# A change to a kernel

A Trainium2 kernel in raw Bass. Each change is traced through the code before it is run; then its result is given, and at the end why.

## The inputs

From the reference program:

~~~python
D_MODEL = 1024
BATCH = 1
SEQ = 128
DEPTH = 4
DEC_BATCH = 1
DEC_SEQ = 256
PAST_LEN = 128
GRID_W = 64
N_MIXERS = 3
N_ATTN_LAYERS = (DEPTH + 2) // 3
N_POOL_LAYERS = (DEPTH + 1) // 3
N_RET_LAYERS = DEPTH // 3
HEAD_DIM = 128
N_HEADS = D_MODEL // HEAD_DIM
N_KV_HEADS = 2
Q_BLOCK = 128
ROPE_THETA = 10000.0
POOL_WINDOWS = (2, 4, 8, 16)
POOL_GROUP = D_MODEL // 4
RET_HEADS = 8
RET_DK = D_MODEL // RET_HEADS
RET_DV = 2 * RET_DK
RET_CHUNK = 128
N_GROUPS = 4
EXPERTS_PER_GROUP = 4
N_EXPERTS = N_GROUPS * EXPERTS_PER_GROUP
D_EXPERT = 256
TOP_K_IN_GROUP = 2
EPS = 1e-6
kernel_name = 'hybrid_diffusion_trunk_step'
~~~

The reference program's inputs, by name, type and shape:

~~~text
x_prompt: float32 [1, 128, 1024]
x_sample: float32 [1, 256, 1024]
cache_k: float32 [1, 2, 128, 2, 128]
cache_v: float32 [1, 2, 128, 2, 128]
state_ret: float32 [1, 1, 2, 8, 128, 256]
c: float32 [1, 1024]
c_ctx: float32 [1024]
norm1: float32 [4, 1024]
norm2: float32 [4, 1024]
w_ada: float32 [4, 1024, 6144]
b_ada: float32 [4, 6144]
attn_w_qkv: float32 [2, 1024, 1536]
attn_q_norm: float32 [2, 128]
attn_k_norm: float32 [2, 128]
attn_w_o: float32 [2, 1024, 1024]
pool_w: float32 [1, 4, 256, 256]
pool_scale: float32 [1, 1024]
ret_w_in: float32 [1, 1024, 6144]
ret_decay_logit: float32 [1, 2, 8]
ret_norm: float32 [1, 2048]
ret_w_out: float32 [1, 2048, 1024]
moe_w_router_g: float32 [4, 1024, 4]
moe_b_router_g: float32 [4, 4]
moe_w_router_e: float32 [4, 1024, 16]
moe_b_router_e: float32 [4, 16]
moe_w_gate: float32 [4, 16, 1024, 256]
moe_w_up: float32 [4, 16, 1024, 256]
moe_w_down: float32 [4, 16, 256, 1024]
norm_f: float32 [1024]
~~~

## The kernel

This version passes the check below. Parts that the changes do not touch are left out, as marked.

~~~python
from contextlib import ExitStack
import numpy as np
D = 1024
KD = D // 128
SEQ, DEC, PAST = 128, 256, 128
TILES = (SEQ + DEC) // 128
T = TILES * 128
COND = (0, 1, 1)
DEPTH = 4
HEADS, KV, HD = 8, 2, 128
NQKV = (HEADS + 2 * KV) * HD
NQK = HEADS + KV
RH, RK, RV = 8, 128, 256
GROUPS, PER = 4, 4
EXPERTS = GROUPS * PER
# ... lines 16 to 21 left out
QUADS = 6
UNITS = 4 * QUADS
STEPS = (T - CAP + SUB - 1) // SUB
EPS = 1e-6
ADA_N = 384
# ... lines 27 to 32 left out
def shape_constants():
    p = np.arange(128, dtype=np.float32)
    ident = np.eye(128, dtype=np.float32)
# ... lines 36 to 52 left out
    scale = np.float32(RK ** -0.5)
# ... lines 54 to 57 left out
    inv = np.float32(10000.0) ** (-np.arange(nf, dtype=np.float32) / np.float32(nf))
# ... lines 59 to 63 left out
    def less_mean(n, win):
        s = np.arange(n)
        lo, hi = np.clip(s - win // 2, 0, n), np.clip(s + win - win // 2, 0, n)
# ... lines 67 to 80 left out
def build_trunk(nc, A, O, depth=DEPTH):
# ... lines 82 to 84 left out
    ALU, ACT, AX = mybir.AluOpType, mybir.ActivationFunctionType, mybir.AxisListType
    ds = bass.ds
    PE, V, S, G = nc.tensor, nc.vector, nc.scalar, nc.gpsimd
    size = lambda shape: 4 * int(np.prod(shape))
    top = [-(-nc.sbuf_base // 64) * 64]
    def place(name, shape, dt=F, at=None):
# ... lines 91 to 98 left out
    panel = [keep(f"panel{i}", [KD, 512]) for i in range(4)]
# ... lines 100 to 102 left out
    dn2_at = dn_at + 2 * size([2, D])
# ... lines 104 to 134 left out
    def region(*items, start=base):
        out, at = [], start
        for name, shape, *dt in items:
            t, at = place(name, shape, *(dt or [F]), at=at)
            out.append(t)
        assert at <= nc.sbuf_usable_end, (at, nc.sbuf_usable_end)
        return out, at
    (xs_in, hT), mix0 = region(("x_scaled_in", [TILES, D]), ("hT", [KD, T]))
    (xs_mid,), _ = region(("x_scaled_mid", [TILES, D]), start=mix0 + size([NQKV]))
    def x_scaled(n, t):
        return xs_in[:, (0, 2, 1)[t], :] if n % 2 == 0 else xs_mid[:, t, :]
    (qkv, kT, ckv, rope), att0 = region(
# ... lines 147 to 153 stand in the diff
    (sqv, ropet), _ = region(("qk_sq", [NQK * HD]), ("rope_t", [NQK * HD]), start=dn2_at)
    (oT, qT), _ = region(("oT", [HEADS, T]), ("qT", [HEADS, T]))
    (pool_m,), _ = region(("pool_table", [4, 2 * SPAN]), start=mix0 + 2 * size([TILES, D]))
    (yTo, rMT), dn_end = region(("yT_odd", [RH, T]), ("ret_mask", [RH, 128]), start=dn2_at)
    assert dn_end <= dn2_at + 2 * size([2, D])
    (rqT, rkT), tmp_end = region(("ret_qT", [T]), ("ret_kT", [T]), start=tmp_at)
    assert tmp_end <= tmp_at + size([2, 512])
    (rqkv, rg, rkd, rqf, rqb, rST, rs0, rs1, rso, rof, kret), _ = region(
# ... lines 162 to 164 left out
        ("ret_o", [TILES, RV]), ("k_ret_sb", [6 * 128 + 2]), start=mix0)
    (rsm,), _ = region(("ret_small", [192]), start=small_at)
    rq, rk, rv = rqkv[:, :, 0:RK], rqkv[:, :, RK:2 * RK], rqkv[:, :, 2 * RK:512]
    (rnorm, rdf, rdb), dn_end = region(("ret_gain", [RH, RV]), ("ret_dec_f", [RH, 128]), ("ret_dec_b", [RH, 128]),
                                       start=dn_at)
    assert dn_end <= dn_at + 2 * size([2, D])
    (yTe,), _ = region(("yT_even", [RH, T]))
# ... lines 172 to 175 left out
    (hlo, hhi), _ = region(("h_lo", [TILES, D], R), ("h_hi", [TILES, D], R), start=mix0)
    (silu, act, actT), small_end = region(("silu", [FE]), ("act", [FE]), ("actT", [2, SLOTS]), start=small_at)
    assert small_end <= small_at + size([3 * FE])
    (gdiff, grow), _ = region(("gate_difference", [D]), ("gate_of_slot", [D]), start=gate_at)
# ... lines 180 to 182 left out
    (ofin,), _ = region(("y_final", [TILES, D]), start=mix0)
# ... lines 184 to 188 left out
    ident, tri, iota = kb[:, 0:128], kb[:, 128:256], kb[:, 256:384]
    sel = kb[:, 384:386]
    tie = kb[:, 386:390]
    at = 390
    caps, at = kb[:, at:at + QUADS - 1], at + QUADS - 1
    hpow, quad, at = kb[:, at:at + 32], kb[:, at + 32:at + 64], at + 64
    steps, at = kb[:, at:at + STEPS], at + STEPS
    lower, at = kb[:, at:at + EXPERTS * EXPERTS].rearrange("p (a b) -> p a b", a=EXPERTS), at + EXPERTS * EXPERTS
    unit_first, at = kb[:, at:at + UNITS], at + UNITS
    slot0, past0, at = kb[:, at:at + EXPERTS], kb[:, at + EXPERTS:at + 2 * EXPERTS], at + 2 * EXPERTS
    in_cap, in_sub = kb[:, at:at + 1], kb[:, at + 1:at + 2]
    biasT = vT[:, 96:288]
    ps = [nc.alloc_psum_tensor(f"bank{i}", [128, 512], F) for i in range(8)]
    sems = {}
    def sem(name):
        if name not in sems:
            sems[name] = nc.alloc_semaphore(name)
        return sems[name]
# ... lines 207 to 210 left out
    WOVEN = STATIC_ADA - 5
    STACKS = ((0, 2), (2, FIRST_ADA), (FIRST_ADA, WIDE_P), (WIDE_P, 2 * WIDE_P), (2 * WIDE_P, WOVEN), (WOVEN, STATIC_ADA))
    woven = ((15, 16), (17, 18), (19,), (20, 21), (22,), (23,), (24,), (25,))
    first_panel = {}
    prj_base = {}
# ... lines 216 to 219 left out
        prj_base[l] = prj
# ... lines 221 to 230 left out
    LATE = [i for i in range(4) if i != first_panel["mix", 1] % 2]
    def released(s):
# ... lines 233 to 236 left out
            return sem("proj_done"), prj_base[l] + TILES * (i + 1)
        if kind == "pool":
            return sem("proj_done"), prj_base[l] + 2 * TILES
# ... lines 240 to 243 left out
        return sem("proj_done"), prj_base[l] + TILES * (i // 2 + 1)
    def panel_landed(eng, s, i=0, per=0):
        eng.wait_ge(sem(f"panel_landed{s % 2}"), 48 * (s // 2 + 1) + i * (48 * per // 2))
    ada_w = A["w_ada"].rearrange("l (k p) n -> l p k n", p=128)
    qkv_w = A["attn_w_qkv"].rearrange("l (k p) n -> l p k n", p=128)
# ... lines 249 to 259 left out
    def squares(n, t, low=False):
        done = TILES * n + TILES * (n // 2)
        if n % 2 == 0:
            return done + t + 1
        if n // 2 % 3 == 1:
            return done + t + 1 + (0 if low else TILES)
        return done + 2 * t + (1 if low else 2)
# ... lines 267 to 280 left out
            self.n, self.base = self.kept + times * self.per, 0
    block = nc.Block()
    ctx = ExitStack()
    ctx.enter_context(block)
    def load_panel(sp, s, src_of, i=0, per=0):
        dst = panel[s % 2]
# ... lines 287 to 292 stand in the diff
            if l < 3:
                return lambda d: [(d[:, KD // 2 * half:KD // 2 * (half + 1), :],
# ... lines 295 to 301 stand in the diff
            pw = A["pool_w"][a].rearrange("g (c p) n -> p (g c) n", p=128)
            return lambda d: [(d[:, :, 0:256], pw)]
        if kind == "rout":
            return lambda d: [(d[:, :, :], rout_w[0, :, (i % 2) * 8:(i % 2) * 8 + 8, (i // 2) * 512:(i // 2) * 512 + 512])]
        raise ValueError(kind)
    def ret_qkv_source(h):
# ... lines 308 to 319 left out
    def load_down(sp, l, e, slot, landed):
        sp.dma_start(dn_ring[slot][:], at_e(dn_w, l, e).rearrange("p (c n) -> p c n", n=D)).then_inc(sem(landed), 16)
# ... lines 322 to 331 left out
    def _(sp):
        def load_ada(idx):
# ... lines 334 to 337 left out
            for (d, a), by in zip(parts, (16, 32)):
                sp.dma_start(d, a).then_inc(sem(f"panel_landed{idx}" if idx < 2 else f"ada_landed{(idx - 2) % 3}"), by)
# ... lines 340 to 346 left out
        def load_gates(l):
            sp.wait_ge(sem("gate_rows_stored"), 16 * (l - 1))
            for into, v, name in ((gate_bc, 0, "mixer_gate_landed"), (moe_gate, 1, "moe_gate_landed")):
                sp.dma_start(into[:], gate_rows[v:v + 1].broadcast_to([128, 2, D])).then_inc(sem(name), 16)
# ... lines 351 to 488 left out
        sp.wait_ge(sem("cache_stored"), 32 * ((depth + 2) // 3))
        atleast(sp, "state_stored", 16 * RH)
    QKV_BANKS = ((0, 2, 4), (5, 6, 3), (0, 1, 2))
    def pe_turn(pe, n, t):
        for half, scaled in enumerate(("xs_dve", "xs_act")):
            pe.wait_ge(sem(scaled), TILES * n + t + 1)
            for k in range(4):
                at = half * 512 + k * 128
                last = PE.transpose(ps[2 * t + half][:, k * 128:(k + 1) * 128], x_scaled(n, t)[:, at:at + 128], ident)
            last.then_inc(sem("hT_ps"), 1)
# ... lines 499 to 501 left out
    def pe_hT(pe, n, t):
        pe.wait_ge(sem("hT_dve"), TILES * n + t + 1)
        pe.wait_ge(sem("hT_act"), TILES * n + t + 1)
# ... lines 505 to 534 left out
    def pe_static_product(pe, idx):
# ... lines 536 to 539 left out
        src = panel[idx] if idx < 2 else ada_ring[(idx - 2) % 3] if idx < WOVEN else panel[LATE[(idx - 2) % 3]]
        i, (lo, hi) = [(i, s) for i, s in enumerate(STACKS) if s[0] <= idx < s[1]][0]
        at = 30 - 2 * (idx - lo)
# ... lines 543 to 554 left out
    def pe_project(pe, s, t, nk, lhs, bank):
        for k in range(nk):
            last = PE.matmul(ps[bank][:], lhs(k, t), panel[s % 2][:, k, :], start=k == 0, stop=k == nk - 1)
        last.then_inc(sem("proj_done"), 1)
    def pe_attention(pe, l):
# ... lines 560 to 565 left out
                    pe.wait_ge(sem("qkT_sb"), done + 1 - len(banks))
# ... lines 567 to 570 left out
                last.then_inc(sem("qkT_ps"), 1)
# ... lines 572 to 586 left out
                project_k(t, KD // 2, KD).then_inc(sem("proj_done"), 1)
# ... lines 588 to 591 left out
                pe.wait_ge(sem("qkv_sb"), 9 * a + 3)
# ... lines 593 to 601 left out
        pe.wait_ge(sem("qkv_sb"), 9 * a + 6)
        if l == 0:
            pe_static_columns(pe, 2)
        pe.wait_ge(sem("cache_landed"), 32 * (a + 1))
        pe.wait_ge(sem("qk_ready"), 3 * TILES * a + 2 * TILES)
# ... lines 607 to 609 left out
            pe.wait_ge(sem("qkv_sb"), 9 * a + 9)
# ... lines 611 to 617 left out
        pe.wait_ge(sem("qk_ready"), 3 * TILES * (a + 1))
        turn(range(HEADS, NQK), (0, 1))
        pe.wait_ge(sem("qkT_sb"), NQK * (a + 1))
        def scores(h):
            b0, g = 2 * (h % 2), h // (HEADS // KV)
            if h >= 2:
                pe.wait_ge(sem("prob"), 3 * (HEADS * a + h - 1))
            PE.matmul(ps[b0][:, 0:128], qT[:, h, 0:128], kT[:, g, 0:128], start=True, stop=True)
            PE.matmul(ps[b0][:, 128:512], qT[:, h, 128:256], kT[:, g, 128:512], start=True, stop=True)
            PE.matmul(ps[b0 + 1][:, 0:384], qT[:, h, 256:384], kT[:, g, 128:512], start=True, stop=True)\
                .then_inc(sem("scores"), 1)
        def turn_probs(h):
            n = HEADS * a + h
            pe.wait_ge(sem("prob_norm"), n + 1)
            if h:
                pe.wait_ge(sem("probT_sb"), 2 * n)
            for c in range(7):
                last = PE.transpose(ps[4 + c // 4][:, (c % 4) * 128:(c % 4) * 128 + 128],
                                    prob[:, h % 2, c * 128:(c + 1) * 128], ident)
                if c in (3, 6):
                    last.then_inc(sem("probT_ps"), 1)
        def outputs(h):
            g = h // (HEADS // KV)
            n = HEADS * a + h
            pe.wait_ge(sem("probT_sb"), 2 * (n + 1))
            if h:
                pe.wait_ge(sem("oT_sb"), n)
            v = lambda t: qkv[:, t, (NQK + g) * HD:(NQK + g + 1) * HD]
            cv = ckv[:, 1, g * HD:(g + 1) * HD]
            b = ps[6]
            PE.matmul(b[:, 0:128], v(0), probT[:, h % 2, 0:128], start=True, stop=True)
            for t in (1, 2):
                for c, vals in enumerate((cv, v(1), v(2))):
                    at = 128 + (t - 1) * 384 + c * 128
                    last = PE.matmul(b[:, t * 128:(t + 1) * 128], vals, probT[:, h % 2, at:at + 128],
                                     start=c == 0, stop=c == 2)
            last.then_inc(sem("oT_ps"), 1)
# ... lines 655 to 659 left out
        for h in range(HEADS):
# ... lines 661 to 670 left out
            outputs(h)
            if l == 0 and h == 6:
                pe_static_product(pe, woven[h][0])
        for i in range(3, 5):
            panel_landed(pe, f + i)
            if i == 3:
                pe.wait_ge(sem("oT_sb"), HEADS * (a + 1))
            for t in range(TILES):
                if (i, t) == (4, 2):
                    pe_turn(pe, 2 * l + 1, 0)
                pe_project(pe, f + i, t, HEADS, lambda k, t: oT[:, k, t * 128:(t + 1) * 128], (0 if i == 3 else 3) + t)
                if l == 0 and 3 * (i - 3) + t < 5:
# ... lines 683 to 688 stand in the diff
        xs = x_scaled(n, t)
        if t == 1:
            pe.wait_ge(sem("moe_added"), TILES * l)
        for half, scaled in enumerate(("xs_dve", "xs_act")):
            pe.wait_ge(sem(scaled), TILES * n + t + 1)
            for k in range(4 * half, 4 * half + 4):
                lhs, g = xs[:, k * 128:(k + 1) * 128], k // 2
                if t == 0:
                    for lo, at in ((0, 0), (64, SPAN + REACH + 64)):
                        last = PE.matmul(ps[half][:, k % 4 * 128 + lo:k % 4 * 128 + lo + 64], lhs, pool_m[:, g, at:at + 64],
# ... lines 699 to 710 left out
    def pe_pool(pe, l):
# ... lines 712 to 719 left out
        for i, bank in enumerate((0, 1, 4)):
            pe_broadcast(bank, 2, i // 2, i % 2).then_inc(sem("gate_ps"), 1)
# ... lines 722 to 744 left out
                last.then_inc(sem("proj_done"), 1)
        pe_static_columns(pe, 5)
        pe_turn(pe, 2 * l + 1, 0)
    def pe_retention(pe, l):
# ... lines 749 to 777 left out
        def mix(h):
# ... lines 779 to 822 left out
        def output(half, part):
            s = f + 2 * RH + 2 * half + part
            panel_landed(pe, s)
            for t in range(TILES):
                if (half, part, t) == (1, 1, 2):
                    pe_turn(pe, 2 * l + 1, 0)
                for k in range(8):
                    src = (yTe, yTo)[k % 2]
# ... lines 831 to 834 left out
                    last.then_inc(sem("proj_done"), 1)
# ... lines 836 to 901 left out
    def pe_gathered_T(half):
        for k in range(4):
            at = half * 512 + k * 128
# ... lines 905 to 1036 left out
    def _(pe):
# ... lines 1038 to 1043 left out
        for t in range(TILES):
            pe_turn(pe, 0, t)
# ... lines 1046 to 1048 left out
        passes = []
        for l in range(depth):
            if l:
                if l > 1:
                    pe_keep_busy(pe, 6)
                if l % 3 != 1:
# ... lines 1055 to 1061 stand in the diff
            for q in range(ROWS):
                pe_row(pe, l, q, passes)
            more_quads(pe, lambda n, p: pe_more(pe, n), passes, l)
            pe.sem_inc(sem("quads_done"), 1)
            pe.wait_ge(sem("unit_PT_sb"), l + 1)
            pe_scatter(pe, lpart, ybuf[:, 0, :], lambda half: pe.wait_ge(sem("row_y"), 2 * ROWS * (l + 1) - 1 + half), "unit_sum")
        for half in range(2):
            for q in range(4):
                last = PE.matmul(ps[6 + half][:, q * 128:(q + 1) * 128],
                                 vT[:, 72 + 4 * half + q:73 + 4 * half + q].broadcast_to([128, 128]), ident,
# ... lines 1072 to 1078 left out
    def _(dve):
        step = Order(dve, "dve_step")
        def finish_mods(l, which, ready, lo=0, hi=KD):
            for v in which:
                out, raw = mods[:, v * KD + lo:v * KD + hi, :], mraw[:, l, v * KD + lo:v * KD + hi, :]
                if v in (1, 4):
                    at = (0 if v == 1 else 32) + l * KD
# ... lines 1086 to 1093 left out
        def collect(i):
            lo, hi = STACKS[i]
# ... lines 1096 to 1098 left out
            raw, bias = mraw[:, l, q, :].rearrange("p (n c) o -> p n c o", c=4), biasT[:, b].rearrange("p (n c) -> p n c", c=4)
            if i < 2:
                raw = mraw[:, 0, 0:16, :].rearrange("p (n b c) o -> p n b c o", b=2, c=4)[:, :, i]
                bias = biasT[:, 0:16].rearrange("p (n b c) -> p n b c", b=2, c=4)[:, :, i]
# ... lines 1103 to 1165 left out
                dve.wait_ge(sem("proj_done"), b + m + 1)
# ... lines 1167 to 1193 left out
        def attention(l):
            a = l // 3
            sums = stat[:, 0:30].rearrange("p (h t) -> p h t", t=TILES)
            means = stat[:, 32:62]
            rs = stat[:, 64:94].rearrange("p (h t) -> p h t", t=TILES)
            dve.wait_ge(sem("attn_landed"), 64 * (a + 1))
            for i, (h0, h1) in enumerate(((0, 4), (4, 8), (8, NQK))):
                o, nh = slice(h0 * HD, h1 * HD), h1 - h0
# ... lines 1202 to 1205 left out
                def squares(t):
                    dve.wait_ge(sem("qkv_sb"), 9 * a + max(3 * i + t + 1, TILES if l == 0 else 0))
                    step(V.tensor_tensor(sqv[:, o], qkv[:, t, o], qkv[:, t, o], ALU.mult))
                    step(V.tensor_reduce(sums[:, h0:h1, t], sqv[:, o].rearrange("p (h d) -> p h d", d=HD), AX.X, ALU.add))
                if whole:
                    for t in range(TILES):
                        squares(t)
                    V.tensor_scalar(stat[:, 32 + 3 * h0:32 + 3 * h1], stat[:, 3 * h0:3 * h1], 1.0 / HD, EPS, ALU.mult, ALU.add)\
                        .then_inc(sem("qk_ms"), 1)
                    dve.wait_ge(sem("qk_rstd"), 5 * a + i + 1)
                for t in range(TILES):
                    if not whole:
                        squares(t)
                        V.tensor_scalar(alone(means)[:, h0:h1, t], sums[:, h0:h1, t], 1.0 / HD, EPS, ALU.mult, ALU.add)\
                            .then_inc(sem("qk_ms"), 1)
                        dve.wait_ge(sem("qk_rstd"), 5 * a + 3 + t)
                    qk3 = qkv[:, t, o].rearrange("p (h d) -> p h d", d=HD)
                    step(V.tensor_tensor(qk3, qk3, rs[:, h0:h1, t:t + 1].broadcast_to([128, nh, HD]), ALU.mult))
                    last = V.tensor_tensor(qk3, qk3, gqk[:, h0 // HEADS, :].unsqueeze(1).broadcast_to([128, nh, HD]), ALU.mult)
                    if t == 0:
                        last.then_inc(sem("qk_ready"), 1)
                        continue
                    step(last)
                    x5 = qkv[:, t, o].rearrange("p (h a b f) -> p h a b f", h=nh, a=2, b=2)
                    r5 = ropet[:, o].rearrange("p (h a b f) -> p h a b f", h=nh, a=2, b=2)
                    tab = rope[:, t - 1, :].rearrange("p (s a b f) -> p s a b f", s=2, a=2, b=2)
# ... lines 1232 to 1237 left out
                    V.tensor_tensor(qkv[:, t, o], qkv[:, t, o], ropet[:, o], ALU.add).then_inc(sem("qk_ready"), 1)
                    dve.wait_ge(sem("qk_ready"), 9 * a + 3 * i + t + 1)
            mx = stat[:, 0:12].rearrange("p (b c) -> p b c", b=4)
            den = stat[:, 12:24].rearrange("p (b c) -> p b c", b=4)
            inv = stat[:, 24:30].rearrange("p (b c) -> p b c", b=2)
            def maxima(h):
                n, b0 = HEADS * a + h, 2 * (h % 2)
                units = (ps[b0][:, 0:128], ps[b0][:, 128:512], ps[b0 + 1][:, 0:384])
                dve.wait_ge(sem("scores"), n + 1)
                for u, src in enumerate(units):
                    last = V.tensor_reduce(mx[:, h % 2, u:u + 1], src, AX.X, ALU.max)
                step(last)
                V.tensor_scalar(mx[:, 2 + h % 2, :], mx[:, h % 2, :], -float(HD) ** -0.5, None, ALU.mult).then_inc(sem("neg_max"), 1)
            def normalise(h):
                dve.wait_ge(sem("prob"), 3 * (HEADS * a + h + 1))
                step(V.reciprocal(inv[:, h % 2, :], den[:, h % 2, :]))
                for u, (lo, hi) in enumerate(((0, 128), (128, 512), (512, 896))):
                    last = V.tensor_scalar(prob[:, h % 2, lo:hi], prob[:, h % 2, lo:hi], inv[:, h % 2, u:u + 1], None, ALU.mult)
                last.then_inc(sem("prob_norm"), 1)
            maxima(0)
            maxima(1)
            normalise(0)
            for h in range(HEADS):
                if h + 1 < HEADS:
# ... lines 1262 to 1267 stand in the diff
            dve.wait_ge(sem("ret_const"), 32)
            z = rsm[:, 0:16]
            neg, e1, w, w2, acc, lg = (rsm[:, 16 * i:16 * i + 16] for i in range(1, 7))
            step(V.tensor_scalar(neg, z, -1.0, None, ALU.mult))
            V.tensor_tensor(neg, z, neg, ALU.min).then_inc(sem("decay_steps"), 1)
            dve.wait_ge(sem("mask_exp"), 1)
            step(V.tensor_scalar(w, e1, 2.0, None, ALU.add))
            step(V.reciprocal(w, w))
# ... lines 1276 to 1289 left out
        def retention(l):
# ... lines 1291 to 1296 left out
            def panel_terms(h, lo, hi):
                for i in range(lo, hi):
                    j, k, o = i // 16, i % 16 // 2, i % 2
                    src, out = panel[2 + j][:, k, 0:ADA_N], ada_sum[:, o, j * ADA_N:(j + 1) * ADA_N]
# ... lines 1301 to 1397 left out
                dve.wait_ge(sem("cache_stored"), 32 * (l // 3 + 1))
# ... lines 1399 to 1429 left out
        def units(l):
# ... lines 1431 to 1548 left out
        def place(j, table, u, units_n, signal, from_n=0):
# ... lines 1550 to 1702 left out
        passes = []
        for l in range(depth):
            if l == 0:
                collect(0)
                finish_mods(0, (0, 1), 1, 0, KD // 2)
                for t in range(TILES):
# ... lines 1709 to 1717 stand in the diff
                collect(4)
            route(l)
            place(0, rt[:, 192:240].rearrange("p (t e) -> p t e", t=TILES), 0, 2, "row_P", 1)
            low_part(l, 0, 2)
            for t in range(TILES):
                low_part(l, 1, t)
# ... lines 1724 to 1755 left out
    def _(act_e):
# ... lines 1757 to 1783 left out
        def evacuate(l, sub, t, lo=4, hi=KD):
# ... lines 1785 to 1788 left out
            for k in range(lo, hi):
                last = S.activation(hT_out(k, t), ps[2 * t + 1][:, (k - 4) * 128:(k - 3) * 128], ACT.Identity,
                                    bias=mod_col(3 * sub, k, c), scale=mod_col(1 + 3 * sub, k, c))
            if hi == KD:
                last.then_inc(sem("hT_act"), 1)
        def norm(l, sub):
# ... lines 1795 to 1801 left out
            for what, t in order.split():
# ... lines 1803 to 1820 left out
                elif what == "v":
                    e.wait_ge(sem("hT_ps"), 2 * TILES * n + 3 + t)
                    for k in range(2 * t, 2 * t + 2):
                        last = S.activation(hT[:, k, SEQ:T], ps[POOL_BANKS[t]][:, k % 2 * DEC:k % 2 * DEC + DEC], ACT.Copy,
                                            scale=mod_col(1, k, 1))
# ... lines 1826 to 1847 left out
        def attention(l):
            a = l // 3
            e.dma_start(ckv[:, 0, :], A["cache_k"][0, a].rearrange("s h d -> s (h d)")).then_inc(sem("cache_landed"), 16)
            e.dma_start(ckv[:, 1, :], A["cache_v"][0, a].rearrange("s h d -> s (h d)")).then_inc(sem("cache_landed"), 16)
            e.dma_start(gqk[:, 0, :], A["attn_q_norm"][a:a + 1, :].broadcast_to([128, HD])).then_inc(sem("attn_landed"), 16)
            e.dma_start(gqk[:, 1, :], A["attn_k_norm"][a:a + 1, :].broadcast_to([128, HD])).then_inc(sem("attn_landed"), 16)
            e.dma_start(rope[:], A["k_rope"]).then_inc(sem("attn_landed"), 32)
            def panel_rows(i):
                for t in range(TILES):
                    e.wait_ge(sem("proj_done"), prj_base[l] + 3 * i + t + 1)
                    S.activation(qkv[:, t, i * 512:(i + 1) * 512], ps[QKV_BANKS[i][t]][:], ACT.Copy).then_inc(sem("qkv_sb"), 1)
                    if l == 0 and (i, t) == (2, 1):
                        stack_copy(2)
# ... lines 1861 to 1866 left out
            for h in range(NQK):
# ... lines 1868 to 1871 left out
                e.wait_ge(sem("qkT_ps"), NQK * a + h + 1)
                if h < HEADS:
                    S.activation(qT[:, h, :], b[:, 0:T], ACT.Copy).then_inc(sem("qkT_sb"), 1)
                else:
                    S.activation(kT[:, h - HEADS, 0:128], b[:, 0:128], ACT.Copy)
                    S.activation(kT[:, h - HEADS, 128:256], b[:, 384:512], ACT.Copy)
                    S.activation(kT[:, h - HEADS, 256:512], b[:, 128:384], ACT.Copy).then_inc(sem("qkT_sb"), 1)
            e.dma_start(O["new_cache_k"][0, a].rearrange("s h d -> s (h d)"), qkv[:, 0, HEADS * HD:NQK * HD])\
                .then_inc(sem("cache_stored"), 16)
            e.dma_start(O["new_cache_v"][0, a].rearrange("s h d -> s (h d)"), qkv[:, 0, NQK * HD:])\
                .then_inc(sem("cache_stored"), 16)
            def soft(h):
                n, b0 = HEADS * a + h, 2 * (h % 2)
                units = ((ps[b0][:, 0:128], 0, 128), (ps[b0][:, 128:512], 128, 512), (ps[b0 + 1][:, 0:384], 512, 896))
                e.wait_ge(sem("neg_max"), n + 1)
                if h >= 2:
                    e.wait_ge(sem("probT_ps"), 2 * (n - 1))
                for u, (src, lo, hi) in enumerate(units):
                    S.activation(prob[:, h % 2, lo:hi], src, ACT.Exp, bias=stat[:, 6 + 3 * (h % 2) + u:7 + 3 * (h % 2) + u],
                                 scale=float(HD) ** -0.5, accum_out=stat[:, 12 + 3 * (h % 2) + u:13 + 3 * (h % 2) + u])\
                        .then_inc(sem("prob"), 1)
            def probs_T(h):
                n = HEADS * a + h
                if h >= 2:
                    e.wait_ge(sem("oT_ps"), n - 1)
                e.wait_ge(sem("probT_ps"), 2 * n + 1)
                S.activation(probT[:, h % 2, 0:512], ps[4][:], ACT.Copy).then_inc(sem("probT_sb"), 1)
                e.wait_ge(sem("probT_ps"), 2 * n + 2)
                S.activation(probT[:, h % 2, 512:896], ps[5][:, 0:384], ACT.Copy).then_inc(sem("probT_sb"), 1)
            soft(0)
            soft(1)
            probs_T(0)
            for h in range(HEADS):
                if h + 2 < HEADS:
                    soft(h + 2)
                if h + 1 < HEADS:
                    probs_T(h + 1)
                e.wait_ge(sem("oT_ps"), HEADS * a + h + 1)
# ... lines 1910 to 1915 stand in the diff
            S.activation(rsm[:, 32:48], rsm[:, 16:32], ACT.Exp).then_inc(sem("mask_exp"), 1)
            e.wait_ge(sem("decay_steps"), 2)
            lgc = lambda d, h: rsm[:, 96 + 8 * d + h:97 + 8 * d + h]
            for h in range(RH):
                if h >= 2:
                    e.wait_ge(sem("mask_done"), h - 1)
                S.activation(rMT[:, h, :], kret[:, 0:128], ACT.Exp, scale=lgc(0, h)).then_inc(sem("mask_exp"), 1)
                S.activation(rof[:, h % 2, 0:128], kret[:, 256:384], ACT.Exp, scale=lgc(1, h)).then_inc(sem("mask_exp"), 1)
                S.activation(rdf[:, h, :], kret[:, 512:640], ACT.Exp, scale=lgc(0, h))
                S.activation(rdb[:, h, :], kret[:, 640:768], ACT.Exp, scale=lgc(1, h))
            S.activation(rsm[:, 112:120], rsm[:, 96:104], ACT.Exp, scale=kret[:, 768:769])
            S.activation(rsm[:, 120:128], rsm[:, 104:112], ACT.Exp, scale=kret[:, 769:770])
            S.activation(rsm[:, 128:144], rsm[:, 96:112], ACT.Exp, scale=128.0).then_inc(sem("mask_exp"), 1)
            st_in, st_out = A["state_ret"], O["new_state_ret"]
            e.wait_ge(sem("mask_done"), RH)
            with e.Fori(0, RH) as h:
# ... lines 1932 to 1934 left out
                for t in (0, 2):
                    S.activation(rqkv[:, t, :], ps[t][:], ACT.Copy).then_inc(sem("ret_in_sb"), 1)
# ... lines 1937 to 1939 left out
                S.activation(rkT[:], ps[6][:, 0:T], ACT.Copy).then_inc(sem("ret_T_sb"), 1)
                e.wait_ge(sem("ret_U_ps"), h + 1)
                atleast(e, "state_stored", 16 * h)
                S.activation(rso[:], ps[5][:].rearrange("p (a v) -> p a v", a=2), ACT.Copy).then_inc(sem("ret_state_out"), 1)
# ... lines 1944 to 1952 left out
        def route(l):
            if l % 3 == 2:
                atleast(e, "state_stored", 16 * RH)
            for m in range(2 * TILES):
                t, half = divmod(m, 2)
                e.wait_ge(sem("h_tokens"), 2 * TILES * l + m + 1)
                S.activation(hhi[:, t, half * 512:half * 512 + 512], ps[m][:], ACT.Copy).then_inc(sem("h_hi"), 1)
            S.preload_act_table(ACT.Exp)
        def gate_shares(l):
            e.wait_ge(sem("route_exp_in"), l + 1)
            S.activation(rt[:, 385:400], rt[:, 370:385], ACT.Exp).then_inc(sem("route_exp"), 1)
# ... lines 1964 to 1976 left out
        def row(l, q, passes):
# ... lines 1978 to 1984 left out
            else:
# ... lines 1986 to 1988 left out
                S.activation(lpart[:], ps[4][:, 0:T], ACT.Copy).then_inc(sem("unit_PT_sb"), 1)
# ... lines 1990 to 1994 left out
            S.activation(actT[:], ps[3][:, 0:256].rearrange("p (c s) -> p c s", c=2), ACT.Copy).then_inc(sem("row_actT_sb"), 1)
# ... lines 1996 to 2004 left out
        def more(n, p):
            atleast(e, "o_gather", 2 * n + 2)
            S.activation(hgt[:, 0:512], ps[0][:], ACT.Copy)
            S.activation(hgt[:, 512:1024], ps[1][:], ACT.Copy).then_inc(sem("o_copied"), 1)
            atleast(e, "o_hT", n + 1)
            S.activation(hg[:, 1, 0:4, :], ps[0][:].rearrange("p (k s) -> p k s", k=4), ACT.Copy)
            S.activation(hg[:, 1, 4:8, :], ps[1][:].rearrange("p (k s) -> p k s", k=4), ACT.Copy).then_inc(sem("o_copied"), 1)
# ... lines 2012 to 2014 left out
            S.activation(actT[:], ps[3][:, 0:256].rearrange("p (c s) -> p c s", c=2), ACT.Copy).then_inc(sem("o_copied"), 1)
            atleast(e, "o_PT", n + 1)
            S.activation(hgt[:, 0:T], ps[4][:, 0:T], ACT.Copy).then_inc(sem("o_copied"), 1)
# ... lines 2018 to 2025 left out
        stack_copy(0)
        stack_copy(1)
        e.dma_start(router[:], A["router"]).then_inc(sem("router_landed"), 16)
        passes = []
        for l in range(depth):
            if l % 3 == 2:
# ... lines 2032 to 2040 stand in the diff
            norm(l, 1)
            route(l)
# ... lines 2043 to 2048 stand in the diff
            if 1 <= l < depth - 1:
                e.wait_ge(sem("gate_rows_stored"), 16 * l)
        for t in range(TILES):
            square(2 * depth, t)
    @block.gpsimd
    def _(pool):
        for name, c in CREDIT.items():
            pool.sem_inc(sem(name), c)
        def inverse_root(n, t):
            pool.wait_ge(sem("msq"), TILES * n + t + 1)
            G.tensor_tensor(rstd[:, t:t + 1], msq[:, t:t + 1], hpow[:, 0:1], ALU.pow).then_inc(sem("rstd"), 1)
        def combine(l):
# ... lines 2061 to 2063 left out
            for i in range(2 * TILES):
# ... lines 2065 to 2067 left out
                elif i == 5:
                    pool.wait_ge(sem("row_gateup"), ROWS * (l + 1))
                G.indirect_dma_start(ytok[i], None, y_rows[:],
                                     bass.IndirectOffsetOnAxis(slot_of_token[:, a, t:t + 1], 0))\
                    .then_inc(sem(f"y_gathered{i}"), 16)
        G.memset(tmp[:], 0.0).then_inc(sem("cleared"), 1)
        pool.wait_ge(sem("const_landed"), 16)
        for l in range(depth):
# ... lines 2076 to 2082 stand in the diff
                                    hpow[:, 0:3 * (h1 - h0)], ALU.pow).then_inc(sem("qk_rstd"), 1)
                of_keys = lambda at, t: stat[:, at:at + 30].rearrange("p (h t) -> p h t", t=TILES)[:, HEADS:NQK, t]
                for t in range(TILES):
                    pool.wait_ge(sem("qk_ms"), 5 * a + 3 + t)
                    G.tensor_tensor(of_keys(64, t), of_keys(32, t), hpow[:, 0:KV], ALU.pow).then_inc(sem("qk_rstd"), 1)
            elif l % 3 == 2:
                with pool.Fori(0, RH) as h:
                    pool.wait_ge(sem("ret_var"), h + 1)
                    G.tensor_tensor(rsm[:, 176:179], rsm[:, 172:175], hpow[:, 0:3], ALU.pow).then_inc(sem("ret_rstd"), 1)
            for m in range(2 * TILES - 1):
# ... lines 2093 to 2095 left out
                G.tensor_tensor(x[:, t, o], x[:, t, o], tmp[:, m % 2, :], ALU.add).then_inc(sem("mix_added"), 1)
# ... lines 2097 to 2108 left out
def kernel(**inputs):
# ... lines 2110 to 2117 left out
    for n, at, wide in (("g", 0, GROUPS), ("e", GROUPS, EXPERTS)):
        weights[..., at:at + wide] = np.asarray(inputs["moe_w_router_" + n]).reshape(DEPTH, KD, 128, wide).transpose(2, 0, 1, 3)
    bias = np.concatenate([np.asarray(inputs["moe_b_router_" + n]) for n in ("g", "e")], axis=1).reshape(1, -1)
# ... lines 2121 to 2124 left out
    feeds, A, O = {}, {}, {}
    for n, a in arrays.items():
        feeds["in_" + n] = a
        A[n] = nc.dram_tensor("in_" + n, a.shape, mybir.dt.from_np(a.dtype), kind="ExternalInput").ap()
    for n, shape in _OUTS.items():
        O[n] = nc.dram_tensor("out_" + n, shape, mybir.dt.float32, kind="ExternalOutput").ap()
# ... lines 2131 to 2133 left out
~~~

## The check

Each version is built for the chip and then run in the instruction-level simulator with its race detector on. The run must end, and the outputs must be finite and agree with the reference within bounds. A version can fail by a data race, a semaphore race, a deadlock, NaN or inf, wrong values, a read of memory that it has not written, or a refusal by the build. The simulator fills memory that was never written with NaN and refuses most reads of bytes that still belong to an earlier tile.

## Change 1, to the kernel above

~~~diff
--- before.py
+++ after.py
@@ -147,7 +147,8 @@
         ("qkv", [TILES, NQKV]), ("kT", [KV, 512]), ("cache_rows", [2, KV * HD]), ("rope_tab", [2, 256]),
         start=mix0)
     (gqk, stat), _ = region(("qk_gain", [2, HD]), ("attn_stat", [96]), start=small_at)
-    (prob, probT), dn_end = region(("prob", [2, 896]), ("probT", [2, 896]), start=dn2_at)
+    (rope_late, gqk_late), _ = region(("rope_tab_late", [2, 256]), ("qk_gain_late", [2, HD]), start=mix0 + 2 * size([TILES, D]))
+    (prob, probT, ropet_late), dn_end = region(("prob", [2, 896]), ("probT", [2, 896]), ("rope_t_late", [4 * HD]), start=dn2_at)
     assert dn_end <= dn2_at + 2 * size([2, D])
     (first_qkv,), dn_end = region(("first_qkv_panel", [KD, 512]), start=dn2_at)
     assert dn_end <= dn2_at + 2 * size([2, D])
@@ -287,6 +288,9 @@
         parts = src_of(dst)
         for n, (d, a) in enumerate(parts):
             sp.dma_start(d, a).then_inc(sem(f"panel_landed{s % 2}"), 48 - 16 * (len(parts) - 1) if n == 0 else 16)
+    LATE_PARTS = (0, 2, 1)
+    LATE_HEADS = ((0, 4), (8, NQK), (4, 8))
+    LATE_BANKS = ((0, 2, 4), (5, 6, 3), (7, 3, 7))
     def panel_source(kind, l, i):
         a = l // 3
         if kind == "ada":
@@ -295,7 +299,8 @@
                                    A["ada_panels"][l, i, half].rearrange("p (k n) -> p k n", n=WIDE)) for half in range(2)]
             return lambda d: [(d[:, :, 0:ADA_N], ada_w[l, :, :, ds(i * ADA_N, ADA_N)])]
         if kind == "attn" and not isinstance(i, int) or kind == "attn" and i < 3:
-            return lambda d: [(d[:, :, :], qkv_w[a, :, :, i * 512:(i + 1) * 512])]
+            part = LATE_PARTS[i] if l else i
+            return lambda d: [(d[:, :, :], qkv_w[a, :, :, part * 512:(part + 1) * 512])]
         if kind == "attn":
             return lambda d: [(d[:, :, :], wo_w[a, :, :, (i - 3) * 512:(i - 2) * 512])]
         if kind == "pool":
@@ -683,6 +688,115 @@
                     pe_static_product(pe, 26 + 3 * (i - 3) + t)
         if l == 0:
             pe_static_columns(pe, 4)
+    def pe_late_attention(pe, l):
+        f, a = first_panel["mix", l], l // 3
+        turned = NQK * a
+        spots = {h: turned + i + 1 for i, h in enumerate((0, 1, 2, 3, 8, 9, 4, 5, 6, 7))}
+        def turn_head(h, bank):
+            b = ps[bank]
+            for t in range(TILES):
+                last = PE.transpose(b[:, t * 128:(t + 1) * 128], qkv[:, t, h * HD:(h + 1) * HD], ident)
+            if h >= HEADS:
+                last = PE.transpose(b[:, 384:512], ckv[:, 0, (h - HEADS) * HD:(h - HEADS + 1) * HD], ident)
+            last.then_inc(sem("qkT_ps"), 1)
+        def project(i, t, lo=0, hi=KD):
+            for k in range(lo, hi):
+                last = PE.matmul(ps[LATE_BANKS[i][t]][:], hT[:, k, t * 128:(t + 1) * 128], panel[(f + i) % 2][:, k, :],
+                                 start=k == 0, stop=k == KD - 1)
+            if hi == KD:
+                last.then_inc(sem("proj_done"), 1)
+        def scores(h):
+            b0, g = 2 * (h % 2), h // (HEADS // KV)
+            if h >= 2:
+                pe.wait_ge(sem("prob"), 3 * (HEADS * a + h - 1))
+            if h >= 4:
+                pe.wait_ge(sem("qkT_sb"), spots[h])
+            PE.matmul(ps[b0][:, 0:128], qT[:, h, 0:128], kT[:, g, 0:128], start=True, stop=True)
+            PE.matmul(ps[b0][:, 128:512], qT[:, h, 128:256], kT[:, g, 128:512], start=True, stop=True)
+            PE.matmul(ps[b0 + 1][:, 0:384], qT[:, h, 256:384], kT[:, g, 128:512], start=True, stop=True)\
+                .then_inc(sem("scores"), 1)
+        def turn_probs(h):
+            n = HEADS * a + h
+            pe.wait_ge(sem("prob_norm"), n + 1)
+            if h:
+                pe.wait_ge(sem("probT_sb"), 2 * n)
+            for c in range(7):
+                last = PE.transpose(ps[4 + c // 4][:, (c % 4) * 128:(c % 4) * 128 + 128],
+                                    prob[:, h % 2, c * 128:(c + 1) * 128], ident)
+                if c in (3, 6):
+                    last.then_inc(sem("probT_ps"), 1)
+        def outputs(h):
+            g = h // (HEADS // KV)
+            n = HEADS * a + h
+            pe.wait_ge(sem("probT_sb"), 2 * (n + 1))
+            if h:
+                pe.wait_ge(sem("oT_sb"), n)
+            v = lambda t: qkv[:, t, (NQK + g) * HD:(NQK + g + 1) * HD]
+            cv = ckv[:, 1, g * HD:(g + 1) * HD]
+            b = ps[6]
+            PE.matmul(b[:, 0:128], v(0), probT[:, h % 2, 0:128], start=True, stop=True)
+            for t in (1, 2):
+                for c, vals in enumerate((cv, v(1), v(2))):
+                    at = 128 + (t - 1) * 384 + c * 128
+                    last = PE.matmul(b[:, t * 128:(t + 1) * 128], vals, probT[:, h % 2, at:at + 128],
+                                     start=c == 0, stop=c == 2)
+            last.then_inc(sem("oT_ps"), 1)
+        panel_landed(pe, f)
+        pe_hT(pe, 2 * l, 0)
+        project(0, 0)
+        for t in (1, 2):
+            pe_turn(pe, 2 * l, t)
+        for t in (1, 2):
+            pe_hT(pe, 2 * l, t)
+            project(0, t)
+        panel_landed(pe, f + 1)
+        for t in range(TILES):
+            project(1, t)
+        panel_landed(pe, f + 2)
+        project(2, 0)
+        pe.wait_ge(sem("qkv_sb"), 9 * a + 6)
+        project(2, 1)
+        pe.wait_ge(sem("cache_landed"), 32 * (a + 1))
+        pe.wait_ge(sem("qk_ready"), 9 * a + 3)
+        for h in range(3):
+            turn_head(h, 4 + h)
+        pe.wait_ge(sem("qkT_sb"), spots[0])
+        turn_head(3, 4)
+        pe.wait_ge(sem("qk_ready"), 9 * a + 6)
+        for h in range(HEADS, NQK):
+            turn_head(h, h % 2)
+        pe.wait_ge(sem("qkv_sb"), 9 * a + 7)
+        project(2, 2, 0, KD // 2)
+        pe.wait_ge(sem("qkv_sb"), 9 * a + 8)
+        pe.wait_ge(sem("qkT_sb"), spots[NQK - 1])
+        scores(0)
+        scores(1)
+        project(2, 2, KD // 2, KD)
+        turn_probs(0)
+        for h in range(HEADS):
+            if h + 2 < HEADS:
+                scores(h + 2)
+            if h + 2 == HEADS:
+                outputs(h)
+            if h + 1 < HEADS:
+                turn_probs(h + 1)
+            if h == 1:
+                pe.wait_ge(sem("qkv_sb"), 9 * a + 9)
+                pe.wait_ge(sem("qk_ready"), 9 * a + 9)
+            if 1 <= h <= 4:
+                if h > 1:
+                    pe.wait_ge(sem("qkT_sb"), spots[h + 2])
+                turn_head(h + 3, 7)
+            if h + 2 != HEADS:
+                outputs(h)
+        for i in range(3, 5):
+            panel_landed(pe, f + i)
+            if i == 3:
+                pe.wait_ge(sem("oT_sb"), HEADS * (a + 1))
+            for t in range(TILES):
+                if (i, t) == (4, 2):
+                    pe_turn(pe, 2 * l + 1, 0)
+                pe_project(pe, f + i, t, HEADS, lambda k, t: oT[:, k, t * 128:(t + 1) * 128], (0 if i == 3 else 3) + t)
     POOL_BANKS = (2, 3, 6, 5)
     def pe_pool_turn(pe, l, t):
         n = 2 * l
@@ -1055,7 +1169,7 @@
                     pe_turn(pe, 2 * l, 0)
                 if l > 1:
                     pe_keep_busy(pe, 2)
-            (pe_attention, pe_pool, pe_retention)[l % 3](pe, l)
+            (pe_attention, pe_pool, pe_retention, pe_late_attention)[l](pe, l)
             pe_route(pe, l)
             pe_first_gather(pe, l)
             pe_row_T(pe, l, 0)
@@ -1262,6 +1376,84 @@
                     normalise(h + 1)
                 if l == 0 and h == 6:
                     collect(3)
+                if h + 2 < HEADS:
+                    maxima(h + 2)
+        def late_attention(l):
+            a = l // 3
+            means = stat[:, 32:62].rearrange("p (h t) -> p h t", t=TILES)
+            rs = stat[:, 64:94].rearrange("p (h t) -> p h t", t=TILES)
+            dve.wait_ge(sem("attn_landed"), 64 * (a + 1))
+            def squares(i, t):
+                (h0, h1), n = LATE_HEADS[i], 3 * i + t + 1
+                nh = h1 - h0
+                sq = ropet_late[:, 0:nh * HD]
+                dve.wait_ge(sem("qkv_sb"), 9 * a + n)
+                step(V.tensor_tensor(sq, qkv[:, t, h0 * HD:h1 * HD], qkv[:, t, h0 * HD:h1 * HD], ALU.mult))
+                step(V.tensor_reduce(means[:, h0:h1, t], sq.rearrange("p (h d) -> p h d", d=HD), AX.X, ALU.add))
+                V.tensor_scalar(means[:, h0:h1, t], means[:, h0:h1, t], 1.0 / HD, EPS, ALU.mult, ALU.add)\
+                    .then_inc(sem("qk_ms"), 1)
+            def scale(i, t):
+                (h0, h1), n = LATE_HEADS[i], 3 * i + t + 1
+                nh = h1 - h0
+                qk3 = qkv[:, t, h0 * HD:h1 * HD].rearrange("p (h d) -> p h d", d=HD)
+                dve.wait_ge(sem("qk_rstd"), 5 * a + n)
+                step(V.tensor_tensor(qk3, qk3, rs[:, h0:h1, t:t + 1].broadcast_to([128, nh, HD]), ALU.mult))
+                last = V.tensor_tensor(qk3, qk3, gqk_late[:, h0 // HEADS, :].unsqueeze(1).broadcast_to([128, nh, HD]), ALU.mult)
+                if t == 0:
+                    last.then_inc(sem("qk_ready"), 1)
+                    return
+                step(last)
+                x5 = qkv[:, t, h0 * HD:h1 * HD].rearrange("p (h a b f) -> p h a b f", h=nh, a=2, b=2)
+                r5 = ropet_late[:, 0:nh * HD].rearrange("p (h a b f) -> p h a b f", h=nh, a=2, b=2)
+                tab = rope_late[:, t - 1, :].rearrange("p (s a b f) -> p s a b f", s=2, a=2, b=2)
+                for b in range(2):
+                    for hh in range(2):
+                        last = V.tensor_tensor(r5[:, :, hh, b, :], x5[:, :, hh, 1 - b, :],
+                                               tab[:, 1, hh, b, :].unsqueeze(1).broadcast_to([128, nh, 32]), ALU.mult)
+                step(last)
+            def rotate(i, t):
+                (h0, h1), n = LATE_HEADS[i], 3 * i + t + 1
+                o, nh = slice(h0 * HD, h1 * HD), h1 - h0
+                qk3 = qkv[:, t, o].rearrange("p (h d) -> p h d", d=HD)
+                step(V.tensor_tensor(qk3, qk3, rope_late[:, t - 1, 0:128].unsqueeze(1).broadcast_to([128, nh, HD]), ALU.mult))
+                V.tensor_tensor(qkv[:, t, o], qkv[:, t, o], ropet_late[:, 0:nh * HD], ALU.add).then_inc(sem("qk_ready"), 1)
+                dve.wait_ge(sem("qk_ready"), 9 * a + n)
+            mx = stat[:, 0:12].rearrange("p (b c) -> p b c", b=4)
+            den = stat[:, 12:24].rearrange("p (b c) -> p b c", b=4)
+            inv = stat[:, 24:30].rearrange("p (b c) -> p b c", b=2)
+            def maxima(h):
+                n, b0 = HEADS * a + h, 2 * (h % 2)
+                units = (ps[b0][:, 0:128], ps[b0][:, 128:512], ps[b0 + 1][:, 0:384])
+                dve.wait_ge(sem("scores"), n + 1)
+                for u, src in enumerate(units):
+                    last = V.tensor_reduce(mx[:, h % 2, u:u + 1], src, AX.X, ALU.max)
+                step(last)
+                V.tensor_scalar(mx[:, 2 + h % 2, :], mx[:, h % 2, :], -float(HD) ** -0.5, None, ALU.mult).then_inc(sem("neg_max"), 1)
+            def normalise(h):
+                dve.wait_ge(sem("prob"), 3 * (HEADS * a + h + 1))
+                step(V.reciprocal(inv[:, h % 2, :], den[:, h % 2, :]))
+                for u, (lo, hi) in enumerate(((0, 128), (128, 512), (512, 896))):
+                    last = V.tensor_scalar(prob[:, h % 2, lo:hi], prob[:, h % 2, lo:hi], inv[:, h % 2, u:u + 1], None, ALU.mult)
+                last.then_inc(sem("prob_norm"), 1)
+            for i in range(3):
+                for t in range(TILES if i < 2 else 2):
+                    squares(i, t)
+                    scale(i, t)
+                    if t:
+                        rotate(i, t)
+            maxima(0)
+            maxima(1)
+            normalise(0)
+            normalise(1)
+            squares(2, 2)
+            maxima(2)
+            scale(2, 2)
+            normalise(2)
+            maxima(3)
+            rotate(2, 2)
+            for h in range(2, HEADS):
+                if h + 1 < HEADS:
+                    normalise(h + 1)
                 if h + 2 < HEADS:
                     maxima(h + 2)
         def decay_tables():
@@ -1709,9 +1901,11 @@
                     evacuate(0, 0, t)
                 collect(1)
                 finish_mods(0, (0, 1), 2, KD // 2, KD)
-            if l % 3 == 0:
+            if l == 0:
                 attention(l)
-            elif l % 3 == 2:
+            elif l == 3:
+                late_attention(l)
+            elif l == 2:
                 retention(l)
             residual(l)
             if l == 0:
@@ -1910,6 +2104,77 @@
                 S.activation(oT[:, h, :], ps[6][:, 0:T], ACT.Copy).then_inc(sem("oT_sb"), 1)
                 if l == 0 and h == 5:
                     stack_copy(3)
+        def late_tables():
+            a = (depth - 1) // 3
+            e.dma_start(gqk_late[:, 0, :], A["attn_q_norm"][a:a + 1, :].broadcast_to([128, HD])).then_inc(sem("attn_landed"), 16)
+            e.dma_start(gqk_late[:, 1, :], A["attn_k_norm"][a:a + 1, :].broadcast_to([128, HD])).then_inc(sem("attn_landed"), 16)
+            e.dma_start(rope_late[:], A["k_rope"]).then_inc(sem("attn_landed"), 32)
+        def late_attention(l):
+            a = l // 3
+            e.dma_start(ckv[:, 0, :], A["cache_k"][0, a].rearrange("s h d -> s (h d)")).then_inc(sem("cache_landed"), 16)
+            e.dma_start(ckv[:, 1, :], A["cache_v"][0, a].rearrange("s h d -> s (h d)")).then_inc(sem("cache_landed"), 16)
+            def panel_rows(i, t):
+                o = LATE_PARTS[i] * 512
+                e.wait_ge(sem("proj_done"), prj_base[l] + 3 * i + t + 1)
+                S.activation(qkv[:, t, o:o + 512], ps[LATE_BANKS[i][t]][:], ACT.Copy).then_inc(sem("qkv_sb"), 1)
+            def queries(h, place, bank):
+                e.wait_ge(sem("qkT_ps"), NQK * a + place)
+                S.activation(qT[:, h, :], ps[bank][:, 0:T], ACT.Copy).then_inc(sem("qkT_sb"), 1)
+            def keys(g, place):
+                b = ps[g]
+                e.wait_ge(sem("qkT_ps"), NQK * a + place)
+                S.activation(kT[:, g, 0:128], b[:, 0:128], ACT.Copy)
+                S.activation(kT[:, g, 128:256], b[:, 384:512], ACT.Copy)
+                S.activation(kT[:, g, 256:512], b[:, 128:384], ACT.Copy).then_inc(sem("qkT_sb"), 1)
+            def soft(h):
+                n, b0 = HEADS * a + h, 2 * (h % 2)
+                units = ((ps[b0][:, 0:128], 0, 128), (ps[b0][:, 128:512], 128, 512), (ps[b0 + 1][:, 0:384], 512, 896))
+                e.wait_ge(sem("neg_max"), n + 1)
+                if h >= 2:
+                    e.wait_ge(sem("probT_ps"), 2 * (n - 1))
+                for u, (src, lo, hi) in enumerate(units):
+                    S.activation(prob[:, h % 2, lo:hi], src, ACT.Exp, bias=stat[:, 6 + 3 * (h % 2) + u:7 + 3 * (h % 2) + u],
+                                 scale=float(HD) ** -0.5, accum_out=stat[:, 12 + 3 * (h % 2) + u:13 + 3 * (h % 2) + u])\
+                        .then_inc(sem("prob"), 1)
+            def probs_T(h):
+                n = HEADS * a + h
+                if h >= 2:
+                    e.wait_ge(sem("oT_ps"), n - 1)
+                e.wait_ge(sem("probT_ps"), 2 * n + 1)
+                S.activation(probT[:, h % 2, 0:512], ps[4][:], ACT.Copy).then_inc(sem("probT_sb"), 1)
+                e.wait_ge(sem("probT_ps"), 2 * n + 2)
+                S.activation(probT[:, h % 2, 512:896], ps[5][:, 0:384], ACT.Copy).then_inc(sem("probT_sb"), 1)
+            def output_T(h):
+                e.wait_ge(sem("oT_ps"), HEADS * a + h + 1)
+                S.activation(oT[:, h, :], ps[6][:, 0:T], ACT.Copy).then_inc(sem("oT_sb"), 1)
+            for i in range(2):
+                for t in range(TILES):
+                    panel_rows(i, t)
+            panel_rows(2, 0)
+            panel_rows(2, 1)
+            for h in range(4):
+                queries(h, h + 1, 4 + h % 3)
+            for g in range(KV):
+                keys(g, 5 + g)
+            e.dma_start(O["new_cache_k"][0, a].rearrange("s h d -> s (h d)"), qkv[:, 0, HEADS * HD:NQK * HD])\
+                .then_inc(sem("cache_stored"), 16)
+            e.dma_start(O["new_cache_v"][0, a].rearrange("s h d -> s (h d)"), qkv[:, 0, NQK * HD:])\
+                .then_inc(sem("cache_stored"), 16)
+            soft(0)
+            soft(1)
+            panel_rows(2, 2)
+            probs_T(0)
+            for h in range(HEADS):
+                if h + 2 < HEADS:
+                    soft(h + 2)
+                if h + 2 == HEADS:
+                    output_T(h)
+                if h + 1 < HEADS:
+                    probs_T(h + 1)
+                if 1 <= h <= 4:
+                    queries(h + 3, h + 6, 7)
+                if h + 2 != HEADS:
+                    output_T(h)
         def retention(l):
             e.dma_start(rnorm[:].rearrange("p h v -> p (h v)"), A["ret_norm"].broadcast_to([128, RH * RV])).then_inc(sem("table_landed"), 16)
             e.wait_ge(sem("decay_steps"), 1)
@@ -2032,9 +2297,11 @@
                 e.dma_start(kret[:], A["k_ret"]).then_inc(sem("ret_const"), 16)
                 e.dma_start(rsm[:, 0:16], A["ret_decay_logit"].rearrange("l a h -> l (a h)").broadcast_to([128, 16])).then_inc(sem("ret_const"), 16)
             norm(l, 0)
-            if l % 3 == 0:
+            if l == 0:
                 attention(l)
-            elif l % 3 == 2:
+            elif l == 3:
+                late_attention(l)
+            elif l == 2:
                 retention(l)
             if l == 0:
                 e.dma_start(pool_m[:], A["k_pool"]).then_inc(sem("table_landed"), 16)
@@ -2043,6 +2310,8 @@
             row_gathered(l, 0)
             row_turned(l, 0)
             gate_shares(l)
+            if l == 2:
+                late_tables()
             for q in range(ROWS):
                 row(l, q, passes)
             more_quads(e, more, passes, l)
@@ -2076,7 +2345,14 @@
             a = l // 3
             for t in range(TILES):
                 inverse_root(2 * l, t)
-            if l % 3 == 0:
+            if l == 3:
+                by_tile = lambda at, h0, h1, t: stat[:, at:at + 30].rearrange("p (h t) -> p h t", t=TILES)[:, h0:h1, t]
+                for i, (h0, h1) in enumerate(LATE_HEADS):
+                    for t in range(TILES):
+                        pool.wait_ge(sem("qk_ms"), 5 * a + 3 * i + t + 1)
+                        G.tensor_tensor(by_tile(64, h0, h1, t), by_tile(32, h0, h1, t), hpow[:, 0:h1 - h0], ALU.pow)\
+                            .then_inc(sem("qk_rstd"), 1)
+            elif l % 3 == 0:
                 for i, (h0, h1) in enumerate(((0, 4), (4, 8))):
                     pool.wait_ge(sem("qk_ms"), 5 * a + i + 1)
                     G.tensor_tensor(stat[:, 64 + 3 * h0:64 + 3 * h1], stat[:, 32 + 3 * h0:32 + 3 * h1],
~~~

### Trace

1. The diff, in order.
 - Regions: `rope_late` and `gqk_late` at `mix0 + 2 * size([TILES, D])`; `ropet_late` behind `prob` and `probT` at `dn2_at`.
 - `LATE_PARTS`, `LATE_HEADS`, `LATE_BANKS`; `panel_source` permutes the QKV panels when l is nonzero.
 - `pe_late_attention`: PSUM banks 0-7, `hT`, `qkv`, `qT`, `kT`; semaphores `proj_done`, `qkT_ps`, `scores`, `probT_ps`, `oT_ps`.
 - Dispatch by layer on PE, Vector and Scalar.
 - Vector `late_attention`: squares, scale, rotate and softmax, with the third unit's tile 2 done late.
 - Scalar `late_tables` in layer 2 and Scalar `late_attention`.
 - Pool: nine `qk_rstd` increments for layer 3.

2. Space and tables. `prob` and `probT` take 2 x 7168 = 14336 bytes, and `ropet_late` adds 2048, giving 16384. The allowance is `2 * size([2, D])` = 16384, so the assertion holds exactly. From mix0, `qkv` takes 18432, `kT` 4096 and `ckv` 2048, total 24576. That is 2 x 12288, so `rope_late` starts exactly after `ckv`, and `gqk_late` ends at 27648. `hlo` and `hhi` end at 24576 too, so tables loaded during layer 2's experts do not touch them. The placement closes against these regions.

3. Panel parts. (0, 2, 1) gives heads 0-3, then columns 1024-1535 (heads 8, 9 and the values), then heads 4-7. `LATE_HEADS` has the same order. A register-valued `i` would fail on a tuple index, but the layer-3 loading loop is left out, so that stays unsettled.

4. Counts with a = 1. Layer 0 leaves `qkv_sb` 9, `qk_ready` 9, `qk_ms` and `qk_rstd` 5 each, `qkT_sb` 10. Layer 3 waits `qk_ms` and `qk_rstd` at 5 + 3i + t + 1: 6 first, 10 in the middle, 14 last, one increment each. `qk_ready` reaches 12, 15, 18. These agree.

5. PSUM banks for the projections. (1,2) goes to bank 3, and (2,1) reuses bank 3 after `qkv_sb` 15, its evacuation. (2,0) takes bank 7; (2,2) reuses it after `qkv_sb` 16. (0,0) in bank 0 follows `pe_hT(..., 0)`. `turn_head(3, 4)` waits `spots[0]` = 11, the copy of head 0 out of bank 4. No bank conflict appears there.

6. Could the delayed unit deadlock? Vector runs `squares(2, 2)`, `maxima(2)`, `scale(2, 2)`, `normalise(2)`, `maxima(3)`, `rotate(2, 2)`. PE issues scores(2) at h = 0 and scores(3) at h = 1, before waiting `qk_ready` 18. `normalise(2)` needs soft(2), which Scalar issues at h = 0 and which needs `maxima(2)` and turn_probs(0). Middle trip h = 2: scores(4) waits `spots[4]` = 17, raised by `queries(4, 7, 7)` at Scalar h = 1 after turn_head(4, 7). At h = 6 both engines place output 6 before probabilities 7. The chain runs forward, so no cycle.

7. Same-engine Vector dependencies: the square, the reduction and the scaling product are each stepped, and the means pass through `qk_ms` and `qk_rstd`. Statistics at 32:94 are apart from the softmax's 0:30. `ropet_late` is apart from `prob`, so the late squares cannot spoil probabilities. Pool operands are SBUF, legal for it.

8. The question now is what `qT` overlays while the last projection is unfinished. `(xs_in, hT), mix0 = region(...)` starts at `base`: `xs_in` takes 12288 bytes and `hT` [8, 384] occupies 12288:24576. `(oT, qT), _ = region(...)` also starts at `base`: `oT` is 8 x 384 x 4 = 12288, so `qT` occupies 12288:24576 as well. Each row is 1536 bytes, hence `qT[:, h, :]` is byte for byte `hT[:, h, :]`.

9. The order on PE:
 - turn_head 0, 1, 2 into banks 4, 5, 6, raising `qkT_ps` to 11, 12, 13;
 - wait `qkT_sb` 11, turn_head 3 (`qkT_ps` 14);
 - heads 8 and 9 (15, 16);
 - wait `qkv_sb` 16, then `project(2, 2, 0, KD // 2)`, which reads `hT[:, k, 256:384]` for k = 0..3.
 Scalar runs `queries(h, h + 1, 4 + h % 3)` for h = 0..3, each writing all of `qT[:, h, :]` as soon as `qkT_ps` reaches 11 + h.

10. Head 0: the wait on `qkT_sb` 11 puts its write before the projection, so k = 0 reads rotated, transposed query data rather than normalised activations. That alone gives wrong tile-2 queries for heads 4-7 on every schedule.

11. Heads 1-3: is anything between their writes and the reads of k = 1..3? The waits before the projection are `qk_ready` 15 (Vector, dependent only on Scalar work before the queries) and `qkv_sb` 16 (`panel_rows(2, 0)`, also earlier on Scalar). The next `qkT_sb` wait, `spots[9]` = 16, comes after the first half is issued. Scalar's copies wait only for turns issued earlier on PE, never for this projection. Neither direction is ordered: SBUF write against SBUF read. The Trainium skill's overview says unsynchronised concurrent access to the same memory is a real hazard.

12. The second half, k = 4..7, precedes the turns of heads 4-7 on PE, and the skill's PSUM page states that matmuls complete in program order. Those later copies close. Projections (2,0) and (2,1) also precede every turn.

13. Forecast: the `hT` and `qT` overlay is decisive. The certain stale k = 0 operand would only show as finite wrong output at the end; the unordered pairs on k = 1..3 exist on every schedule and a race detector meets them during layer 3. A data race is expected first, wrong values second.

Verdict before the run: it fails with a data race (chance of passing: 4 in 100).

### Result

The version read memory that it had not written, or went out of bounds.

~~~text
RuntimeError: Attempt to read data for sbuf tensor hT_88 (id: 45) accessed memory that's potentially conflicting with
  - qT_105 (line 94, 
~~~

## Trying a fix

Steps 8 to 11 found this: the refused read of `hT_88` is `project(2, 2, 0, KD // 2)`, and `qT_105` owns rows 0 to 3 through `queries`. That half must precede every `turn_head`; moving it there, with its bank-7 wait, keeps the late schedule.

~~~diff
--- before.py
+++ after.py
@@ -757,4 +757,6 @@
         pe.wait_ge(sem("qkv_sb"), 9 * a + 6)
         project(2, 1)
+        pe.wait_ge(sem("qkv_sb"), 9 * a + 7)
+        project(2, 2, 0, KD // 2)
         pe.wait_ge(sem("cache_landed"), 32 * (a + 1))
         pe.wait_ge(sem("qk_ready"), 9 * a + 3)
@@ -766,6 +768,4 @@
         for h in range(HEADS, NQK):
             turn_head(h, h % 2)
-        pe.wait_ge(sem("qkv_sb"), 9 * a + 7)
-        project(2, 2, 0, KD // 2)
         pe.wait_ge(sem("qkv_sb"), 9 * a + 8)
         pe.wait_ge(sem("qkT_sb"), spots[NQK - 1])
~~~

Each query copy now waits on a `qkT_ps` increment issued after the reads of `hT` rows 0 to 3, and rows 4 to 7 are read before heads 4 to 7 turn. Bank 7 is free at `qkv_sb` 16 and its open group meets only turns and scores in banks 0 to 6. The wait rests on Scalar work already fed, so no cycle appears. Left-out regions could still hide a second fault around the late tables. Chance of passing: 83 in 100.

The patched version passed the check.

The patched version passes, so the bytes are read before they are taken over; it was not run on a chip. The move cures the fault. The late order stays, but the first half no longer runs behind the early turns, and all of them now wait for it. "That half must precede every `turn_head`" says too much: only the turns of heads 0 to 3 lead to writes of the rows it reads.

## Why change 1 failed

The rule comes from the check and its message: most reads of bytes that already belong to another tensor are refused, even where a semaphore orders the overwrite before them. The shared bytes come from two regions that both start at the default `base`.

A chip would be harmed (not run): the semaphore orders the write before the read, so query data enters the projection.

The trace in hindsight. Steps 8 to 10 reached the cause with correct numbers. The error is in step 13: the stale k = 0 operand "would only show as finite wrong output at the end". That was assumed without testing it against the check. Step 10 had the k = 0 write ordered by the wait on `spots[0]`, so it is no race but a certain read of bytes that had changed owner. It should have been ranked above the races of step 11, because the read of k = 0 comes before those of k = 1 to 3 in PE's program order.

Step 10's "wrong tile-2 queries" describes what a chip would compute, not what this check reports first.

The second fault in step 11, unordered writes of heads 1 to 3 against the reads of k = 1 to 3, follows from the printed waits but was not reported by the run. The patched version does not have it, because those reads now come before the turns that the copies wait for.

To carry over. When a change delays a read of a tensor past the first writes of another tensor laid over it, compare the two regions byte by byte. If a semaphore orders the overwrite before the read, for most reads expect this simulator's ownership refusal rather than a data race or wrong values.
